# A change to a kernel

A Trainium2 kernel in raw Bass. Each change is traced through the code before it is run; then its result is given, and at the end why.

## The inputs

From the reference program:

~~~python
D_MODEL = 1024
BATCH = 1
SEQ = 256
DEPTH = 1
N_META = 16
POOL_WIDTH = D_MODEL // 2
POOL_WINDOWS = (2, 4, 8, 16)
POOL_GROUP = POOL_WIDTH // len(POOL_WINDOWS)
N_HEADS = 8
HEAD_DIM = 64
ATTN_WIDTH = N_HEADS * HEAD_DIM
Q_BLOCK = 128
RMS_EPS = 1e-6
IN_SIZES = (POOL_WIDTH, POOL_WIDTH, ATTN_WIDTH, ATTN_WIDTH, ATTN_WIDTH, ATTN_WIDTH, N_HEADS, D_MODEL, D_MODEL)
N_IN = 2 * POOL_WIDTH + 4 * ATTN_WIDTH + N_HEADS + 2 * D_MODEL
DEPTH_2 = 2
CHUNK = 64
EPS = 1e-6
N_A_LAYERS = DEPTH_2 // 2
N_B_LAYERS = DEPTH_2 - N_A_LAYERS
A_HEADS = 6
A_HEAD_DIM = 128
A_WIDTH = A_HEADS * A_HEAD_DIM
CONV_K = 4
B_HEADS = 6
QK_NOPE = 128
QK_ROPE = 64
V_HEAD = 128
Q_LORA = 256
KV_LORA = 256
B_WIDTH = B_HEADS * V_HEAD
ROPE_THETA = 10000.0
N_MEM = 256
MEM_HEADS = 4
MEM_HEAD_DIM = 64
MEM_WIDTH = MEM_HEADS * MEM_HEAD_DIM
D_FF = 2816
MIX_WIDTH = A_WIDTH + MEM_WIDTH
A_IN = 4 * A_WIDTH + 2 * A_HEADS + MEM_WIDTH
B_IN = Q_LORA + MEM_WIDTH
_drawn_inputs = setup_inputs
def setup_inputs(seed=0):
    out = dict(first_inputs(seed))
    for name, value in second_inputs(seed + 1).items():
        if name != "x":
            out[name + "_2"] = value
    return out
def setup_inputs(seed=0):
    import zlib
    import numpy as np
    out = dict(_drawn_inputs(seed))
    spreads = {}
    factors = {'norm_g': 4.756,
     'ffn1_norm_2': 4.481,
     'mix_norm_2': 3.507,
     'ffn2_norm_2': 5.605,
     'mem_norm_2': 8.0,
     'a_out_norm_2': 5.469,
     'b_q_norm_2': 8.0,
     'kv_in_norm_2': 8.0,
     'kv_lat_norm_2': 8.0,
     'final_norm_2': 2.814}
    for name, (base, spread) in spreads.items():
        noise = np.random.default_rng([zlib.crc32(name.encode()), seed]).standard_normal(out[name].shape)
        drawn = base * np.exp(spread * noise) if base else spread * noise
        out[name] = __import__('jax').numpy.asarray(drawn.astype(out[name].dtype))
    for name, factor in factors.items():
        out[name] = (out[name] * factor).astype(out[name].dtype)
    return out
~~~

## The kernel

This version passes the check below. Parts that the changes do not touch are left out, as marked.

~~~python
from contextlib import ExitStack
import numpy as np
import concourse.bass as bass
from concourse import mybir
F32 = mybir.dt.float32
F32R = mybir.dt.float32r
I32 = mybir.dt.int32
ALU = mybir.AluOpType
ACT = mybir.ActivationFunctionType
AX = mybir.AxisListType
P = 128
D = 1024
KC = D // P
SEQ = 256
META = 16
TOK = META + SEQ
# ... lines 17 to 19 left out
DH, DK = 6, 128
# ... lines 21 to 44 left out
RING = 4
UNIT = 11 * P
# ... lines 47 to 64 left out
def in_tile(t):
    return FIRST_TILE["in_a"] + (t if t < 3 else t + 1)
# ... lines 67 to 76 left out
C_CONV = C_POOL + 4
C_OUTG = C_CONV + 72
# ... lines 79 to 83 left out
C_INV = C_ALOG + 1
N_PARAM = C_INV + 1
LEVELS, GROUPS = 7, 2
K_ID = 0
K_ONE = K_ID + P
# ... lines 89 to 100 left out
FORGET, MEM_A, MEM_B, MLA, HEADS = 0, 8, 12, 16, 22
# ... lines 102 to 110 left out
def outputs_before(a):
    return (min(a, MLA) - MEM_A) // 2 + max(a - MLA, 0)
def program(nc, dram, out):
    with ExitStack() as ctx:
        def place(name, at, shape, dtype=F32):
            return (nc.alloc_sbuf_tensor_at(name, list(shape), dtype, offset=at),
                    (at + int(np.prod(shape[1:])) * 4 + 31) // 32 * 32)
        x, at = place("x", (nc.sbuf_base + 31) // 32 * 32, [P, KC, SEQ])
        xg, at = place("xg", at, [P, 2, KC, TOK], F32R)
        xg_hi, xg_lo = xg[:, 0], xg[:, 1]
        at_raw = at
        raw, at = place("raw", at, [P, RAW, 2, UNIT])
        w_hi, at = place("w_hi", at, [P, RING, UNIT], F32R)
        w_lo, at = place("w_lo", at, [P, RING, UNIT], F32R)
        acc, at = place("acc", at, [P, TOK])
        sq, at = place("sq", at, [P, 2, TOK])
        root, at = place("root", at, [P, TOK])
        rstd, at = place("rstd", at, [P, TOK])
        rstd_mem, at = place("rstd_mem", at, [P, SEQ])
        par, at = place("par", at, [P, N_PARAM])
        const, at = place("const", at, [P, N_CONST])
        mem_k, at = place("mem_k", at, [P, 2, 2, SEQ])
        mem_v, at = place("mem_v", at, [P, 2, 2, SEQ])
        scaled, _ = place("scaled", at - 4 * 4 * 2 * SEQ, [P, KC, SEQ])
# ... lines 135 to 141 stand in the diff
        mix_end = at
        spread_r, _ = place("spread_r", at, [P, 2, P])
        gate_n, at = place("gate_n", at, [P, 2, SEQ])
        gate_s, at = place("gate_s", at, [P, 2, SEQ])
        hid, at_kv = place("hid", at, [P, 2, SEQ])
        xk_hi, at = place("xk_hi", at_kv, [P, KC, SEQ], F32R)
        xk_lo, at = place("xk_lo", at, [P, KC, SEQ], F32R)
        assert at <= nc.sbuf_usable_end
        c_kv, at = place("c_kv", free0 + 10 * 4 * SEQ, [P, 2, SEQ])
        c_hi, at = place("c_hi", at, [P, 2, SEQ], F32R)
        c_lo, at = place("c_lo", at, [P, 2, SEQ], F32R)
        rot_k, at = place("rot_k", at, [P, 2, SEQ])
        k_nope, at = place("k_nope", at_kv, [P, 6, SEQ])
        k_rope, at = place("k_rope", at, [P, 2, SEQ])
        v_mla, at = place("v_mla", at, [P, 2, 6 * P])
        assert at <= nc.sbuf_usable_end
        qz, at_k1 = place("qz", free0, [P, 8, SEQ])
        k1, at = place("k1", at_k1, [P, 4, TOK])
        v1, at = place("v1", at, [P, 2, 4, 192])
        v_meta, at = place("v_meta", at, [P, 512])
        v_turn, at = place("v_turn", at, [P, 64])
        s_meta, at = place("s_meta", at, [P, 2, P])
        pt1, at = place("pt1", at, [P, 640])
        z_attn, at_z = place("z_attn", at, [P, 4, SEQ])
        turns4, _ = place("turns4", at, [P, 4, SEQ])
        z_pool, at_u = place("z_pool", at_z, [P, 4, SEQ])
        u1, at = place("u1", at_u, [P, 4, TOK])
# ... lines 169 to 171 left out
        y1, at = place("y1", at_y, [P, 4, SEQ])
        assert at <= nc.sbuf_usable_end
        x0, at = place("x0", at_g, [P, KC, TOK])
        wf = par[:, 0:184]
        wf_hi, at = place("wf_hi", at, [P, 184], F32R)
        wf_lo, at = place("wf_lo", at, [P, 184], F32R)
        assert at <= at_m
        s1, at = place("s1", at_g, [P, 8, N_MASK1])
        pool_tmp, at = place("pool_tmp", at, [P, 2, TOK])
        assert at <= at_m
        sq_in, _ = place("sq_in", at_m, [P, KC, TOK])
        cb, at = place("cb", at_m, [P, 8, TOK])
        bias, at = place("bias", at, [P, 2, N_MASK1])
        assert at <= nc.sbuf_usable_end
        lf, at = place("lf", at_z, [8, SEQ + META])
        lf2, at = place("lf2", at, [8, SEQ + META])
        c8, at = place("c8", at, [8, TOK])
        assert at <= at_u
        pos, at = place("pos", at_u, [P, SEQ], I32)
        ang, at = place("ang", at, [P, SEQ])
        turn, at = place("turn", at, [P, SEQ])
        assert at <= at_u + 4 * 4 * TOK
        pool_hi, at = place("pool_hi", free0, [P, 4, SEQ], F32R)
        pool_lo, at = place("pool_lo", at, [P, 4, SEQ], F32R)
        assert at <= at_k1
        y_hi, at = place("y_hi", at_u, [P, 8, SEQ], F32R)
        assert at <= at_g
        y_lo, at = place("y_lo", at_k1, [P, 8, SEQ], F32R)
        mem_hi, at = place("mem_hi", at_g, [P, KC, SEQ], F32R)
        mem_lo, at = place("mem_lo", at, [P, KC, SEQ], F32R)
        gated, at = place("gated", at_z, [P, 2, 512])
        merged, at = place("merged", at_y, [P, 2, SEQ])
        kqv, at = place("kqv", free0, [P, 18, SEQ])
        gate_a, at = place("gate_a", at, [P, DH, SEQ])
        qm_a, at_w = place("qm_a", at, [P, 2, SEQ])
        cx, at = place("cx", at_w, [P, 2, SEQ + 4])
        cy, at = place("cy", at, [P, 2, SEQ])
        csq, at_b = place("csq", at, [P, 4, SEQ])
        inv_x, at = place("inv_x", at_w, [P, GROUPS, 3, P])
# ... lines 211 to 220 stand in the diff
        om_a, _ = place("om_a", at_s, [P, 2, SEQ])
        spread, at_d = place("spread", at, [P, DH, SEQ])
        p_a, at_p = place("p_a", at, [P, 2, 512])
        pt_a, at_p = place("pt_a", at_p, [P, 512])
        assert at_p <= at_d
        dec, at = place("dec", at_d, [P, DH, SEQ])
        at_n = at + DH * SEQ * 4
        inv_f, at = place("inv_f", at_d, [P, GROUPS, 3, P])
# ... lines 229 to 235 stand in the diff
        a_t, at = place("a_t", at_a, [P, 2 * DH, P])
        assert at <= nc.sbuf_usable_end
        wba, at = place("wba", at_a, [P, 394])
        wba_hi, at = place("wba_hi", at, [P, 394], F32R)
        wba_lo, at = place("wba_lo", at, [P, 394], F32R)
        assert at <= nc.sbuf_usable_end
        tails = [at_raw + (i * UNIT + KC * P) * 4 for i in range(2 * RAW)]
        k_dec = [place(f"k_dec{i}", tails[i], [P, 3, P])[0] for i in range(2)]
        triangles = [place(f"triangles{i}", tails[2 + i], [P, n, P])[0] for i, n in enumerate((3, 3, 2))]
        cat_hi_a, at = place("cat_hi_a", free0, [P, 8, SEQ], F32R)
        cat_lo_a, at = place("cat_lo_a", at, [P, 8, SEQ], F32R)
        lat, at = place("lat", free0, [P, 2, SEQ])
        lat_hi, at = place("lat_hi", at, [P, 2, SEQ], F32R)
        lat_lo, at = place("lat_lo", at, [P, 2, SEQ], F32R)
        rot_s, at_s = place("rot_s", at, [P, 3, SEQ])
        qsq, _ = place("qsq", at, [P, 2, SEQ])
        cat_lo_b, at = place("cat_lo_b", at_s, [P, 8, SEQ], F32R)
        s_b, at = place("s_b", at, [P, 2, 512])
        pt_b, at = place("pt_b", at, [P, 512])
        qm_b, at = place("qm_b", at, [P, MEMH, SEQ])
        sq_b, _ = place("sq_b", at, [P, KC, SEQ])
        q_nope, at = place("q_nope", at, [P, 6, SEQ])
        q_rope, at = place("q_rope", at, [P, 3, SEQ])
        q_raw, _ = place("q_raw", at, [P, 3, SEQ])
        cat_hi_b, at = place("cat_hi_b", at, [P, 8, SEQ], F32R)
        assert at <= mix_end
        eps_c, one_c, half_c = small[:, 0:1], small[:, 1:2], small[:, 2:3]
# ... lines 263 to 266 left out
        ba_col = cols[:, 0:76].rearrange("p (c r) -> p c r", c=2)
        b_col, g_col = ba_col[:, :, 0:6], ba_col[:, :, 32:38]
        sums = cols[:, 80:104].rearrange("p (c h) -> p c h", c=2)
# ... lines 270 to 276 stand in the diff
            return ctx.enter_context(nc.semaphore(name))
# ... lines 278 to 280 left out
        evac = sem("evac")
        par_in, x_in, mem_in, pos_in, wba_in, const_in, mask_in = (
            sem(n) for n in ("par_in", "x_in", "mem_in", "pos_in", "wba_in", "const_in", "mask_in"))
# ... lines 284 to 289 left out
        xk_half, xk_ready = sem("xk_half"), sem("xk_ready")
# ... lines 291 to 297 stand in the diff
        scores_ready, rowmax_ready, exp_ready = sem("scores_ready"), sem("rowmax_ready"), sem("exp_ready")
        probs_ready, pt_ready, pt_copied = sem("probs_ready"), sem("pt_ready"), sem("pt_copied")
        heads_done, o_copied = sem("heads_done"), sem("o_copied")
# ... lines 301 to 315 left out
        gate_silu, tap_done = sem("gate_silu"), sem("tap_done")
# ... lines 317 to 319 left out
        rows_out, spread_in, last_ready, sums_ready, root_done, kv_ready, late_ready, vt_done, kt_done = (
# ... lines 321 to 333 stand in the diff
        scaled_ready, out_ready, stored = sem("scaled_ready"), sem("out_ready"), sem("stored")
        spread_ready, rows_ready = sem("spread_ready"), sem("rows_ready")
        ident = const[:, K_ID:K_ID + P]
        ones = const[:, K_ONE:K_ONE + P]
# ... lines 338 to 342 left out
        def piece(tensor, u, b, n=1):
            return tensor[:, u % RING, b * P:(b + n) * P]
# ... lines 345 to 355 left out
        def probs_t(a):
            return {"forget": pt1, "mem_a": pt_a}.get(kind(a), pt_b)
# ... lines 358 to 360 left out
        def joined_halves(which, t, i=0):
            return which != "b2" or t >= 2 or not isinstance(i, int)
        def chunks_of(j):
# ... lines 364 to 371 stand in the diff
            return main[3 - 3 * g]
# ... lines 373 to 376 left out
        def by_three(bank):
            return bank[:, 0:3 * P].rearrange("p (h n) -> p h n", h=3)
# ... lines 379 to 385 left out
        rec = (main[1], main[2], main[3], main[0])
# ... lines 387 to 395 left out
        def _(sp):
# ... lines 397 to 411 left out
            for j in range(2):
                half = slice(KC // 2 * j, KC // 2 * (j + 1))
# ... lines 414 to 432 left out
        def _(act):
            local = [0]
            def link(ins):
                local[0] += 1
                ins.then_inc(act_chain, 1)
                act.wait_ge(act_chain, local[0])
# ... lines 439 to 447 left out
            def slot(u, off=0):
                if u + RING < 2 * SLABS:
                    split_hi(u + RING, off)
# ... lines 451 to 490 left out
            for i in range(2):
                half = slice(i * KC * P // 2, (i + 1) * KC * P // 2)
                act.activation(w_hi[:, 0, half], raw[:, 0, 0, half], ACT.Copy).then_inc((half_hi, hi_ready)[i], 1)
            for u in range(1, RING + 2):
                if u < 3:
                    rows = slice((u - 1) * KC // 2, u * KC // 2)
                    act.activation(sq_in[:, rows, :], x0[:, rows, :], ACT.Square).then_inc(sq_ready, u)
# ... lines 498 to 500 left out
            for u in range(40):
# ... lines 502 to 509 left out
                if u == POOL_AT:
                    act.wait_ge(pool_taken, 4)
                    act.activation(y_hi[:, 0:4, :], y1[:, :, :], ACT.Copy).then_inc(y_hi_ready, 1)
                if 0 <= a - 1 < MEM_A:
                    copy_pt(a - 1)
                if u == 2:
                    act.wait_ge(f_ready, 1)
# ... lines 517 to 524 stand in the diff
                    act.wait_ge(ang_ready, 2)
# ... lines 526 to 539 left out
                if u == 22:
                    act.wait_ge(pt_ready, 9)
                    act.activation(pt1[:, 384:640], side[1][:, 0:256], ACT.Copy).then_inc(pt_copied, 1)
                    act.wait_ge(scores_ready, 8)
                    act.dma_start(mem_x[:, :, :], dram["mem"]).then_inc(mem_in, 16)
                if u == 23:
                    act.wait_ge(pooled_ready, 4)
                    act.activation(pool_hi[:, :, :], pooled[:, :, :], ACT.Copy).then_inc(pool_hi_ready, 1)
# ... lines 548 to 585 left out
            def residual(m, t, c, name, i, per):
                act.wait_ge(evac, t + m + 1 + i * per)
                row = m if isinstance(i, int) else i * per + m
# ... lines 589 to 595 left out
            def ffn(which):
# ... lines 597 to 607 left out
                def up(t, i=0):
# ... lines 609 to 623 left out
                    row = t if isinstance(i, int) else i * 4 + t
# ... lines 625 to 729 left out
            def copy_packed(g, level):
                act.wait_ge(first_ready, 2 * level - 1 + g)
                act.activation(inv_f[:, g, :, :], by_three(packed(g)), ACT.Copy).then_inc(f_copied, 1)
            for level in range(1, LEVELS):
                for g in range(GROUPS):
                    copy_packed(g, level)
                for g in range(GROUPS):
                    act.wait_ge(x_ready, 2 * level - 1 + g)
                    act.activation(inv_x[:, g, :, :], by_three(product(g)), ACT.Copy).then_inc(x_copied, 1)
            exps(MEM_A)
            for g in range(GROUPS):
                copy_packed(g, LEVELS)
# ... lines 742 to 782 stand in the diff
            root_of("kv", SEQ)
# ... lines 784 to 791 left out
            for t, tile in enumerate((FIRST_TILE["gu_b0"], FIRST_TILE["gu_b0_up"])):
# ... lines 793 to 796 left out
                act.activation(gate_s[:, t, :], gate_n[:, t, :], ACT.Silu).then_inc(silu_ready, 1)
                slot(u0 + 2 * t + 1)
                act.wait_ge(hid_ready, f * FT + t + 1)
                act.activation(h_hi[:, t, :], hid[:, t, :], ACT.Copy).then_inc(h_hi_ready, 1)
                if t == 0:
                    act.wait_ge(lat_done, 2)
                    act.activation(c_hi[:, :, :], c_kv[:, :, :], ACT.Copy).then_inc(lat_hi_ready, 1)
# ... lines 804 to 828 left out
            r0, out0 = first_unit("w_qrope"), first_unit("w_out_b")
# ... lines 830 to 883 left out
        def _(dve):
            local = [0]
            def link(ins):
                local[0] += 1
                ins.then_inc(dve_chain, 1)
                dve.wait_ge(dve_chain, local[0])
            def low(dst, src, hi):
                return dve.tensor_tensor(dst, src, hi.bitcast(F32), ALU.subtract)
# ... lines 892 to 897 left out
            def slot(u, off=0):
                if u + RING - 1 < 2 * SLABS:
                    split_lo(u + RING - 1, off)
            def unit_done(u, off=0):
                dve.wait_ge(unit_used, u + 1 + off)
# ... lines 903 to 990 left out
            def taken(dst, t, scale, rows=P, c=0):
                n = 1
                for s in dst.shape[1:]:
                    n *= s
                return dve.tensor_tensor(dst, main[t % 4][0:rows, c:c + n], scale, ALU.mult)
# ... lines 996 to 1241 left out
            def grams(h):
                bank = gram_bank(h)
                dve.wait_ge(decay_ready, h // 3 + 1)
                dve.wait_ge(gram, h + 1)
                for c in range(2):
                    dve.scalar_tensor_tensor(n_lo[:, h, c, :], bank[:, c * P:(c + 1) * P], k_rate[:, c, h:h + 1],
                                             dec[:, h, c * P:(c + 1) * P], ALU.mult, ALU.mult)
                dve.tensor_tensor(a_t[:, 2 * h:2 * h + 2, :], bank[:, SEQ:2 * SEQ].rearrange("p (c n) -> p c n", c=2),
                                  dec[:, h, :].rearrange("p (c n) -> p c n", c=2), ALU.mult).then_inc(n_ready, 1)
            def pack(g):
                dve.wait_ge(turned, g + 1)
                both = n_lo[:, heads_of(g), 0, :]
                dve.copy_predicated(both, causal.bitcast(I32).unsqueeze(1).to_broadcast([P, 3, P]),
                                    by_three(turn_bank(g))).then_inc(second_ready, 1)
                dve.wait_ge(second_ready, g + 1)
                dve.tensor_tensor(inv_c[:, g, :, :], both, level_mask(0), ALU.mult).then_inc(c_first, 1)
            def first_factor(g, level):
                dst = inv_d[:, g, :, :] if level < LEVELS else d_t[:, heads_of(g), 0, :]
                dve.wait_ge(joined, 2 * level - 1 + g)
                dve.tensor_tensor(dst, by_three(packed(g)), triangle(level), ALU.mult).then_inc(first_ready, 1)
# ... lines 1262 to 1265 left out
            def convolve(t, taps):
                for j in taps:
                    ins = dve.scalar_tensor_tensor(cy[:, t % 2, :], cx[:, t % 2, j:j + SEQ],
                                                   par[:, C_CONV + 4 * t + j:C_CONV + 4 * t + j + 1],
# ... lines 1270 to 1272 left out
                    elif j == 1:
# ... lines 1274 to 1280 stand in the diff
                    dve.wait_ge(evac, BA_TILE + 1)
                    dve.tensor_scalar(sp1[32:38, :], ba[32:38, :], par[32:38, C_DT:C_DT + 1], None, ALU.add)\
                       .then_inc(ba_dve, 1)
                unit_done(u0 + t)
                if t < 18:
                    if t >= 2:
                        dve.wait_ge(conv_done, t - 1)
                    taken(cx[:, t % 2, 3:3 + SEQ], in_tile(t), rstd[:, 0:SEQ]).then_inc(evac, 1)
                else:
                    taken(qm_a[:, t - 18, :] if t < 20 else gate_a[:, t - 20, :], in_tile(t),
                          rstd[:, 0:SEQ]).then_inc(evac, 1)
# ... lines 1292 to 1308 left out
                if t == 10:
# ... lines 1310 to 1312 left out
                    dve.reciprocal(b_col, b_col).then_inc(col_copied, 1)
# ... lines 1314 to 1325 left out
                if t == 16:
# ... lines 1327 to 1331 left out
                    dve.tensor_scalar(q_eps, sums[:, :, 6:12], EPS * DK, None, ALU.mult)
                    link(dve.tensor_tensor(k_neg, k_rate, e_g, ALU.mult))
                    dve.tensor_scalar(k_neg, k_neg, -1.0, None, ALU.mult)
# ... lines 1335 to 1351 stand in the diff
                        first_factor(g, level)
# ... lines 1353 to 1359 left out
            def by_heads(dst, bank, j, seen):
                dve.wait_ge(rec_pe, seen)
                dve.tensor_copy(dst[:, 3 * j:3 * j + 3], bank[:, 0:3 * P].rearrange("p (h n) -> p h n", h=3))\
                   .then_inc(rec_dve, 1)
# ... lines 1364 to 1367 left out
            for j in range(2):
# ... lines 1369 to 1375 stand in the diff
                for h in range(3 * j, 3 * j + 3):
# ... lines 1377 to 1415 stand in the diff
            t0, u0 = FIRST_TILE["lat"], first_unit("w_lat")
            slot(u0)
            make_rstd("kv", rstd, SEQ)
            begin_norm("kvlat")
            unit_done(u0)
            taken(c_kv[:, 0, :], t0, rstd[:, 0:SEQ]).then_inc(evac, 1)
            slot(u0 + 1)
            unit_done(u0 + 1)
            taken(c_kv[:, 1, :], t0 + 1, rstd[:, 0:SEQ]).then_inc(evac, 1)
# ... lines 1425 to 1430 left out
            taken(rot_k[:, 0, :], t0, rstd[:, 0:SEQ]).then_inc(evac, 1)
            u0, f = first_unit("w_gu_b0"), FFNS.index("b1")
            for t, tile in enumerate((FIRST_TILE["gu_b0"], FIRST_TILE["gu_b0_up"])):
                unit_done(u0 + 2 * t)
                taken(gate_n[:, t, :], tile, rstd[:, 0:SEQ]).then_inc(evac, 1)
# ... lines 1436 to 1506 left out
            r0, out0 = first_unit("w_qrope"), first_unit("w_out_b")
# ... lines 1508 to 1592 left out
        def _(gp):
            done = 0
            def link(ins):
                nonlocal done
                done += 1
                ins.then_inc(pool_chain, 1)
                gp.wait_ge(pool_chain, done)
# ... lines 1600 to 1657 left out
            gp.wait_ge(consts_set, 3)
            half = half_c.to_broadcast([P, 12]).rearrange("p (c h) -> p c h", c=2)
            gp.wait_ge(sums_ready, 1)
            gp.tensor_tensor(k_root, sums[:, :, 0:6], half, ALU.pow).then_inc(root_done, 1)
            for h in range(DH):
                gp.wait_ge(n_ready, h + 1)
                gp.tensor_tensor(a_t[:, 2 * h:2 * h + 2, :], a_t[:, 2 * h:2 * h + 2, :],
                                 causal.unsqueeze(1).to_broadcast([P, 2, P]), ALU.mult).then_inc(a_masked, 1)
            gp.wait_ge(late_ready, 1)
            gp.wait_ge(gram, DH)
# ... lines 1668 to 1670 left out
            for level in range(1, LEVELS):
                for g in range(GROUPS):
# ... lines 1673 to 1675 left out
                    else:
# ... lines 1677 to 1682 stand in the diff
            gp.wait_ge(evac, FIRST_TILE["in_b"] + 1)
# ... lines 1684 to 1687 left out
            gp.tensor_tensor(q_scale, q_var_c, half_c.to_broadcast([P, 2]), ALU.pow).then_inc(q_scaled, 1)
        @block.tensor
        def _(pe):
            def bank_of(t, off=0):
                if t >= 4:
                    pe.wait_ge(evac, t - 3 + off)
                return main[t % 4]
            def triple(dst, a_hi, a_lo, b_hi, b_lo, first, last):
                pe.matmul(dst, a_hi, b_hi, start=first, stop=False)
                pe.matmul(dst, a_lo, b_hi, start=False, stop=False)
                return pe.matmul(dst, a_hi, b_lo, start=False, stop=last)
            def unit_begin(u, off=0):
                pe.wait_ge(lo_ready, u + 1 + off)
            def unit_end(ins):
                ins.then_inc(unit_used, 1)
# ... lines 1703 to 1709 left out
            xs_hi, xs_lo = xg_hi[:, :, 0:SEQ], xg_lo[:, :, 0:SEQ]
# ... lines 1711 to 1963 left out
            def mix_out(name, hi, lo, ready):
                order = sorted(range(KC), key=lambda k: ready[k])
                for m in range(KC):
                    u, bank = first_unit("w_" + name) + m, bank_of(FIRST_TILE[name] + m)
                    unit_begin(u)
                    for n, k in enumerate(order):
                        if m == 0:
                            pe.wait_ge(cat_ready, ready[k])
# ... lines 1972 to 1986 left out
            def first_level(g):
                pe.wait_ge(evac, in_tile(22 + g) + 1)
# ... lines 1989 to 1995 stand in the diff
                if t == 2:
                    bank = bank_of(BA_TILE)
                    pe.wait_ge(small_lo, 2)
                    for k in range(KC):
                        w = slice(k * 38, k * 38 + P)
                        ins = triple(bank[:, 0:SEQ], wba_hi[:, w], wba_lo[:, w], xs_hi[:, k], xs_lo[:, k],
# ... lines 2002 to 2013 left out
                if t == 9:
                    pe.wait_ge(ba_dve, 2)
                    for c in range(2):
                        ins = pe.transpose(side[2][:, 38 * c:38 * (c + 1)], ba[:, c * P:(c + 1) * P],
                                           ident[0:38, 0:38])
                    ins.then_inc(ba_t, 1)
                if t == 13:
                    pe.wait_ge(csilu, 6)
                    for j in range(2):
                        if j == 1:
                            pe.wait_ge(col_copied, 3)
# ... lines 2025 to 2032 stand in the diff
                    elif h == 1:
# ... lines 2034 to 2043 left out
                if t in (19, 21, 23):
# ... lines 2045 to 2049 left out
                        pe.wait_ge(vt_done, j)
                    for i in range(4):
# ... lines 2052 to 2075 stand in the diff
                        pe.wait_ge(vt_done, 3)
# ... lines 2077 to 2088 left out
            def each(banks, parts, waits):
                for j in range(2):
                    for sem_, value in waits[j]:
                        pe.wait_ge(sem_, value)
                    for h in range(3 * j, 3 * j + 3):
                        dst = banks[j][:, (h - 3 * j) * P:(h - 3 * j + 1) * P]
# ... lines 2095 to 2101 stand in the diff
            for g in range(GROUPS):
# ... lines 2103 to 2105 left out
            turn_probs(MEM_A)
# ... lines 2107 to 2113 stand in the diff
                 (((rec_dve, 1),), ((rec_dve, 2),)))
# ... lines 2115 to 2117 left out
            each(rec[0:2], [(lambda h: d_t[:, h, 1, :], lambda h: rhs1[:, h, :])],
                 (((rec_dve, 7),), ((rec_dve, 10),)))
# ... lines 2120 to 2163 stand in the diff
                    ins = out_rows(m, (2 * j, 2 * j + 1))
                    if j == 2:
                        unit_end(ins)
            for m in range(3, KC):
                unit_begin(out0 + m)
                bank = bank_of(tile0 + m)
# ... lines 2170 to 2249 left out
            out0 = first_unit("w_out_b")
# ... lines 2251 to 2396 left out
    for which, gu, down in (("a1", v["ffn1_w_gu_2"][0], v["ffn1_w_down_2"][0]),
                            ("a2", v["ffn2_w_gu_2"][0], v["ffn2_w_down_2"][0]),
                            ("b1", v["ffn1_w_gu_2"][1], v["ffn1_w_down_2"][1]),
                            ("b2", v["ffn2_w_gu_2"][1], v["ffn2_w_down_2"][1])):
# ... lines 2401 to 2436 left out
    par = np.zeros((P, N_PARAM), np.float32)
# ... lines 2438 to 2477 left out
~~~

## The check

Each version is built for the chip and then run in the instruction-level simulator with its race detector on. The run must end, and the outputs must be finite and agree with the reference within bounds. A version can fail by a data race, a semaphore race, a deadlock, NaN or inf, wrong values, a read of memory that it has not written, or a refusal by the build. The simulator fills memory that was never written with NaN and refuses most reads of bytes that still belong to an earlier tile.

## Change 1, to the kernel above

~~~diff
--- before.py
+++ after.py
@@ -135,7 +135,6 @@
         cos, at = place("cos", at, [P, SEQ])
         sin, at = place("sin", at, [P, SEQ])
         small, at = place("small", at, [P, 96])
-        ident_r, at = place("ident_r", at, [24, 24], F32R)
         free0 = at
         h_both, at = place("h_both", free0, [P, 2, FT, SEQ], F32R)
         h_hi, h_lo = h_both[:, 0], h_both[:, 1]
@@ -211,10 +210,8 @@
         inv_c, at = place("inv_c", at, [P, GROUPS, 3, P])
         rhs1, at_l = place("rhs1", at_w, [P, DH, P])
         vn1, at_l = place("vn1", at_l, [P, DH, P])
-        rows_lo, at_l = place("rows_lo", at_l, [24, SEQ], F32R)
         assert max(at, at_l) <= at_b
         ba, at_c = place("ba", at_b, [38, SEQ])
-        rows_hi, _ = place("rows_hi", at_b, [24, SEQ], F32R)
         cols, at_s = place("cols", at_c, [P, 256])
         sp1, at = place("sp1", at_s, [38, SEQ])
         sp2, at = place("sp2", at, [38, SEQ])
@@ -229,7 +226,7 @@
         inv_d, at = place("inv_d", at, [P, GROUPS, 3, P])
         d_t, at = place("d_t", at, [P, DH, 2, P])
         assert at <= at_n
-        o_a, _ = place("o_a", at_d, [P, DH, SEQ])
+        o_t, _ = place("o_t", at_d, [P, 2, DH, P])
         n_lo, at_a = place("n_lo", at_n, [P, DH, 2, P])
         state, at = place("state", at_n, [P, DH, P])
         vn0, at = place("vn0", at, [P, DH, P])
@@ -270,7 +267,8 @@
         k_rate, k_root, kv_scale, k_neg, e_g, q_eps, o_sum = (
             cols[:, a:a + 12].rearrange("p (c h) -> p c h", c=2) for a in (104, 116, 128, 140, 152, 164, 208))
         g_last = cols[:, 184:190]
-        o_inv = cols[:, 220:232]
+        o_inv = cols[:, 220:232].rearrange("p (c h) -> p c h", c=2)
+        o_square = cols[:, 232:244].rearrange("p (c h) -> p c h", c=2)
         main = [ctx.enter_context(nc.psum_tensor(f"main{i}", [P, 512], F32)) for i in range(4)]
         side = [ctx.enter_context(nc.psum_tensor(f"side{i}", [P, 512], F32)) for i in range(4)]
         def sem(name):
@@ -291,7 +289,7 @@
         k_taken, v_taken = sem("k_taken"), sem("v_taken")
         ss_ready, root_ready, rstd_ready = sem("ss_ready"), sem("root_ready"), sem("rstd_ready")
         dve_chain, act_chain, pool_chain = sem("dve_chain"), sem("act_chain"), sem("pool_chain")
-        consts_set, ident_ready = sem("consts_set"), sem("ident_ready")
+        consts_set = sem("consts_set")
         small_hi, small_lo, extra_done = sem("small_hi"), sem("small_lo"), sem("extra_done")
         col_ready, col_copied = sem("col_ready"), sem("col_copied")
         f_ready, f_act, c_ready = sem("f_ready"), sem("f_act"), sem("c_ready")
@@ -321,13 +319,15 @@
             sem(n) for n in ("rows_out", "spread_in", "last_ready", "sums_ready", "root_done", "kv_ready",
                              "late_ready", "vt_done", "kt_done"))
         o_root_done, o_inv_ready = sem("o_root_done"), sem("o_inv_ready")
+        o_reduced = sem("o_reduced")
         turned_v, turned_k = sem("turned_v"), sem("turned_k")
         c_masked, x_ready, x_copied, joined, f_copied, first_ready, turned, second_ready = (
             sem(n) for n in ("c_masked", "x_ready", "x_copied", "joined", "f_copied", "first_ready", "turned",
                              "second_ready"))
         c_first, triangles_in, q_decayed = sem("c_first"), sem("triangles_in"), sem("q_decayed")
         rec_pe, rec_act, rec_dve = sem("rec_pe"), sem("rec_act"), sem("rec_dve")
-        og_pe, og_act, og_dve = sem("og_pe"), sem("og_act"), sem("og_dve")
+        o_squared, o_summed, o_early, o_turned, o_gated = (
+            sem(n) for n in ("o_squared", "o_summed", "o_early", "o_turned", "o_gated"))
         cat_hi_ready, cat_ready = sem("cat_hi_ready"), sem("cat_ready")
         lat_done, lat_hi_ready, lat_ready = sem("lat_done"), sem("lat_hi_ready"), sem("lat_ready")
         rope_ready = sem("rope_ready")
@@ -364,8 +364,8 @@
             return [0, 1] if j == 0 else [j + 1] if j < KC - 1 else []
         def pool_tile(g):
             return side[g // 2][:, g % 2 * SEQ:(g % 2 + 1) * SEQ]
-        def scale_bank(j):
-            return side[j]
+        def turned_bank(j):
+            return (side[0], side[3], side[1])[j]
         def gram_bank(h):
             return (side[3], side[1], side[0])[h % 3]
         def packed(g):
@@ -517,8 +517,6 @@
                     link(act.activation(lf2[:, :], lf[:, :], ACT.Abs))
                     link(act.activation(lf2[:, :], lf2[:, :], ACT.Exp, scale=-1.0))
                     act.activation(lf2[:, :], lf2[:, :], ACT.Ln, bias=one_c[0:8, :]).then_inc(f_act, 1)
-                    act.wait_ge(const_in, 16)
-                    act.activation(ident_r[:, :], ident[0:24, 0:24], ACT.Copy).then_inc(ident_ready, 1)
                 if u == 10:
                     act.wait_ge(ang_ready, 1)
                     act.activation(cos[:, :], ang[:, :], ACT.Sin).then_inc(trig, 1)
@@ -742,41 +740,47 @@
             def new_values(dst, j, seen):
                 act.wait_ge(rec_pe, seen)
                 act.activation(dst[:, 3 * j:3 * j + 3, :], rec[j][:, 0:3 * P], ACT.Copy).then_inc(rec_act, 1)
-            def square_outputs(c):
-                o_c = o_a[:, :, c * P:(c + 1) * P]
+            def square_outputs(c, j):
+                heads = slice(3 * j, 3 * j + 3)
                 if c == 0:
-                    for j in range(2):
-                        ins = act.activation(k_dec[j][:, :, :], o_c[:, 3 * j:3 * j + 3, :], ACT.Square)
+                    act.wait_ge(rec_dve, 3 + j)
+                    ins = act.activation(k_dec[j][:, :, :], o_t[:, 0, heads, :], ACT.Square)
                 else:
-                    ins = act.activation(rhs1[:, :, :], o_c, ACT.Square)
-                ins.then_inc(og_act, 1)
+                    act.wait_ge(rec_pe, 11 + j)
+                    ins = act.activation(rhs1[:, heads, :], by_three(rec[2 + j]), ACT.Square)
+                ins.then_inc(o_squared, 1)
             new_values(vn0, 0, 1)
             new_values(vn0, 1, 2)
-            slot(u0 + 25)
             exps(MEM_A + 1)
             copy_pt(MEM_A)
-            act.wait_ge(rec_dve, 4)
-            square_outputs(0)
+            for j in range(2):
+                square_outputs(0, j)
             exps(MEM_A + 2)
             copy_pt(MEM_A + 1)
             new_values(vn1, 0, 9)
             new_values(vn1, 1, 10)
             exps(MEM_A + 3)
             copy_pt(MEM_A + 2)
-            act.wait_ge(rec_dve, 12)
-            square_outputs(1)
+            act.activation(root[:, 0:1], one_c, ACT.Sqrt, bias=eps_c)
+            for j in range(2):
+                square_outputs(1, j)
+            act.wait_ge(o_summed, 2)
+            act.activation(o_inv[:, 1, :], o_sum[:, 1, :], ACT.Sqrt).then_inc(o_root_done, 1)
             copy_pt(MEM_A + 3)
+            def gate(j):
+                pair = slice(2 * j, 2 * j + 2)
+                act.activation(gate_a[:, pair, :], gate_a[:, pair, :], ACT.Silu).then_inc(gate_silu, 1)
+            gate(0)
             act.wait_ge(o_copied, outputs_before(MEM_B))
             act.activation(cat_hi_a[:, 6:8, :], om_a[:, :, :], ACT.Copy).then_inc(cat_hi_ready, 1)
-            act.wait_ge(og_dve, 1)
-            act.activation(o_inv, cols[:, 208:220], ACT.Sqrt).then_inc(o_root_done, 1)
+            gate(1)
+            slot(u0 + 25)
             act.wait_ge(evac, in_tile(25) + 1)
             for j in range(3):
-                pair = slice(2 * j, 2 * j + 2)
-                act.activation(gate_a[:, pair, :], gate_a[:, pair, :], ACT.Silu).then_inc(gate_silu, 1)
-            for j in range(3):
-                act.wait_ge(og_dve, 2 + 2 * (j + 1))
-                act.activation(cat_hi_a[:, 2 * j:2 * j + 2, :], o_a[:, 2 * j:2 * j + 2, :], ACT.Copy)\
+                if j == 1:
+                    gate(2)
+                act.wait_ge(o_gated, j + 1)
+                act.activation(cat_hi_a[:, 2 * j:2 * j + 2, :], gate_a[:, 2 * j:2 * j + 2, :], ACT.Copy)\
                    .then_inc(cat_hi_ready, 1)
             mix_out("out_a", "ffn_a2")
             ffn("a2")
@@ -1274,7 +1278,7 @@
                         link(ins)
                     else:
                         ins.then_inc(tap_done, 1)
-            for t in range(26):
+            for t in range(25):
                 if t == 3:
                     dve.wait_ge(extra_done, 2)
                     taken(ba[:, :], BA_TILE, rstd[0:38, 0:SEQ], 38).then_inc(evac, 1)
@@ -1335,17 +1339,15 @@
                 if t == 18:
                     dve.wait_ge(root_done, 1)
                     dve.tensor_tensor(kv_scale, k_root, b_col, ALU.mult).then_inc(kv_ready, 1)
-                if t >= 18 and t - 18 < DH:
-                    grams(t - 18)
-                if t in (23, 24):
-                    pack(t - 23)
-                if t == 24:
+                if 18 <= t < 21:
+                    grams(2 * (t - 18))
+                    grams(2 * (t - 18) + 1)
+                if t in (21, 22):
+                    pack(t - 21)
+                if t == 23:
                     dve.wait_ge(triangles_in, 3 * 16)
                     for g in range(GROUPS):
                         first_factor(g, 1)
-            def split_rows(n):
-                link(dve.tensor_copy(rows_hi[0:n, :], side[3][0:n, 256:512]))
-                return low(rows_lo[0:n, :], side[3][0:n, 256:512], rows_hi[0:n, :])
             for level in range(1, LEVELS):
                 if level > 1:
                     for g in range(GROUPS):
@@ -1369,7 +1371,7 @@
                 by_heads(state, rec[2 + j], j, 3 + j)
             normalise(MEM_A + 1)
             for j in range(2):
-                by_heads(o_a[:, :, 0:P], rec[j], j, 5 + j)
+                by_heads(o_t[:, 0], rec[j], j, 5 + j)
             row_maxima(MEM_A + 2)
             for j in range(2):
                 dve.wait_ge(rec_pe, 7 + j)
@@ -1377,39 +1379,50 @@
                     dve.scalar_tensor_tensor(rhs1[:, h, :], rec[2 + j][:, (h - 3 * j) * P:(h - 3 * j + 1) * P],
                                              k_neg[:, 1, h:h + 1], kqv[:, 12 + h, P:SEQ], ALU.mult, ALU.add)\
                        .then_inc(rec_dve, 1)
+            def sum_outputs(c):
+                for j in range(2):
+                    dve.wait_ge(o_squared, 2 * c + j + 1)
+                    squares = rhs1[:, 3 * j:3 * j + 3, :] if c else k_dec[j][:, :, :]
+                    ins = dve.tensor_reduce(o_square[:, c, 3 * j:3 * j + 3], squares, AX.X, ALU.add)
+                    ins.then_inc(o_reduced, 1)
+                dve.wait_ge(o_reduced, 2 * c + 2)
+                dve.scalar_tensor_tensor(o_sum[:, c, :], o_square[:, c, :], 1.0 / DK, q_eps[:, c, :], ALU.mult, ALU.add)\
+                   .then_inc(o_summed, 1)
             normalise(MEM_A + 2)
             row_maxima(MEM_A + 3)
+            sum_outputs(0)
             slot(u0 + 24)
             take_output(om_a[:, 0, :], MEM_A + 1)
             normalise(MEM_A + 3)
             slot(u0 + 25)
+            sum_outputs(1)
+            dve.wait_ge(o_root_done, 1)
+            dve.reciprocal(o_inv[:, 1, :], o_inv[:, 1, :]).then_inc(o_inv_ready, 1)
+            dve.wait_ge(o_inv_ready, 2)
             for j in range(2):
-                by_heads(o_a[:, :, P:SEQ], rec[2 + j], j, 11 + j)
+                heads = slice(3 * j, 3 * j + 3)
+                dve.tensor_tensor(o_t[:, 1, heads, :], by_three(rec[2 + j]),
+                                  o_inv[:, 1, heads].unsqueeze(2).to_broadcast([P, 3, P]), ALU.mult).then_inc(rec_dve, 1)
             take_output(om_a[:, 1, :], MEM_A + 3)
+            def gated_output(j):
+                pair = gate_a[:, 2 * j:2 * j + 2, :]
+                dve.wait_ge(o_turned, j + 1)
+                dve.wait_ge(gate_silu, j + 1)
+                dve.scalar_tensor_tensor(pair, turned_bank(j)[:, :].rearrange("p (h n) -> p h n", h=2),
+                                         par[:, C_OUTG:C_OUTG + 1], pair, ALU.mult, ALU.mult).then_inc(o_gated, 1)
+            def output_lo(j):
+                dve.wait_ge(cat_hi_ready, 2 + j)
+                low(cat_lo_a[:, 2 * j:2 * j + 2, :], gate_a[:, 2 * j:2 * j + 2, :], cat_hi_a[:, 2 * j:2 * j + 2, :])\
+                    .then_inc(cat_ready, 1)
+            gated_output(0)
             dve.wait_ge(cat_hi_ready, 1)
             low(cat_lo_a[:, 6:8, :], om_a[:, :, :], cat_hi_a[:, 6:8, :]).then_inc(cat_ready, 1)
-            dve.wait_ge(og_pe, 1)
-            dve.scalar_tensor_tensor(o_sum, side[3][:, 0:12].rearrange("p (c h) -> p c h", c=2), 1.0 / DK, q_eps,
-                                     ALU.mult, ALU.add).then_inc(og_dve, 1)
-            dve.wait_ge(o_root_done, 1)
-            dve.reciprocal(o_inv, o_inv).then_inc(o_inv_ready, 1)
-            dve.wait_ge(og_pe, 2)
-            split_rows(6).then_inc(og_dve, 1)
-            def output_lo(j):
-                dve.wait_ge(cat_hi_ready, 2 + j)
-                low(cat_lo_a[:, 2 * j:2 * j + 2, :], o_a[:, 2 * j:2 * j + 2, :], cat_hi_a[:, 2 * j:2 * j + 2, :])\
-                    .then_inc(cat_ready, 1)
-            for j in range(3):
-                pair = o_a[:, 2 * j:2 * j + 2, :]
-                dve.wait_ge(og_pe, 3 + j)
-                dve.scalar_tensor_tensor(pair, pair, par[:, C_OUTG:C_OUTG + 1],
-                                         scale_bank(j)[:, :].rearrange("p (h n) -> p h n", h=2), ALU.mult, ALU.mult)\
-                   .then_inc(og_dve, 1)
-                if j > 0:
-                    output_lo(j - 1)
-                dve.wait_ge(gate_silu, j + 1)
-                dve.wait_ge(og_dve, 3 + 2 * j)
-                dve.tensor_tensor(pair, pair, gate_a[:, 2 * j:2 * j + 2, :], ALU.mult).then_inc(og_dve, 1)
+            unit_done(u0 + 25)
+            taken(gate_a[:, 5, :], in_tile(25), rstd[:, 0:SEQ]).then_inc(evac, 1)
+            gated_output(1)
+            output_lo(0)
+            gated_output(2)
+            output_lo(1)
             output_lo(2)
             mix_out("out_a", "ffn_a2")
             ffn("a2")
@@ -1677,6 +1690,11 @@
                         gp.wait_ge(x_ready, 2 * (level - 1) - 1 + g)
                     gp.tensor_tensor(inv_c[:, g, :, :], n_lo[:, heads_of(g), 0, :], level_mask(level), ALU.mult)\
                       .then_inc(c_masked, 1)
+            gp.wait_ge(o_summed, 1)
+            gp.tensor_tensor(o_inv[:, 0, :], o_sum[:, 0, :], half[:, 0, :], ALU.pow).then_inc(o_inv_ready, 1)
+            gp.wait_ge(o_inv_ready, 1)
+            gp.tensor_tensor(o_t[:, 0], o_t[:, 0], o_inv[:, 0, :].unsqueeze(2).to_broadcast([P, DH, P]),
+                             ALU.mult).then_inc(o_early, 1)
             gp.wait_ge(evac, FIRST_TILE["krope"] + 1)
             gp.memset(k_rope[64:P, 0, :], 0.0).then_inc(cleared, 1)
             gp.memset(k_rope[0:64, 1, :], 0.0).then_inc(cleared, 1)
@@ -1989,7 +2007,7 @@
                 pe.matmul(by_three(packed(g)), ident, ident.unsqueeze(1).to_broadcast([P, 3, P]), start=True, stop=True)
                 pe.wait_ge(c_first, g + 1)
                 three(packed(g), lambda i: inv_c[:, g, i, :], lambda i: ident, False).then_inc(joined, 1)
-            for t in range(25):
+            for t in range(24):
                 project(u0 + t, bank_of(in_tile(t))[:, 0:SEQ], xs_hi, xs_lo, 0, XG0["mix_a"] if t == 0 else None)
                 if t == 0:
                     norm_sum("mix_a")
@@ -2025,8 +2043,7 @@
                         for i in range(3):
                             ins = pe.transpose(side[1 + j][:, i * P:(i + 1) * P], kqv[:, 3 * j + i, 0:P], ident)
                         ins.then_inc(turned_k, 1)
-                if t >= 17 and t - 17 < DH:
-                    h = t - 17
+                for h in {17: (0,), 18: (1, 2), 19: (3,), 20: (4, 5)}.get(t, ()):
                     bank = gram_bank(h)
                     if h == 0:
                         pe.wait_ge(sums_ready, 1)
@@ -2052,24 +2069,19 @@
                         ins = pe.transpose(side[2][:, i * P:(i + 1) * P],
                                            kqv[:, 12 + 2 * j + i // 2, i % 2 * P:(i % 2 + 1) * P], ident)
                     ins.then_inc(turned_v, 1)
-                if t == 22:
+                if t == 21:
                     pe.wait_ge(n_ready, 4)
                     turn(0, lambda i: n_lo[:, i, 1, :], turn_bank(0))
-                if t == 24:
+                if t == 22:
                     pe.wait_ge(n_ready, 6)
                     turn(1, lambda i: n_lo[:, i, 1, :], turn_bank(1))
-            unit_begin(u0 + 25)
+            unit_begin(u0 + 24)
             for k in range(KC):
                 if k in (0, KC // 2):
                     first_level(k // (KC // 2))
-                ins = triple(bank_of(in_tile(25))[:, 0:SEQ], piece(w_hi, u0 + 25, k), piece(w_lo, u0 + 25, k),
+                ins = triple(bank_of(in_tile(24))[:, 0:SEQ], piece(w_hi, u0 + 24, k), piece(w_lo, u0 + 24, k),
                              xs_hi[:, k], xs_lo[:, k], k == 0, k == KC - 1)
             unit_end(ins)
-            def along_rows(dst, row, n=24):
-                pick = ident_r[0:n, row:row + 1].to_broadcast([n, P])
-                pe.matmul(dst, pick, rows_hi[0:n, :], start=True, stop=False)
-                return pe.matmul(dst, pick, rows_lo[0:n, :], start=False, stop=True)
-            pe.wait_ge(ident_ready, 1)
             for level in range(1, LEVELS):
                 for g in range(GROUPS):
                     if level == 1 and g == 1:
@@ -2095,7 +2107,7 @@
                         for n, (lhs, rhs) in enumerate(parts):
                             ins = pe.matmul(dst, lhs(h), rhs(h), start=n == 0, stop=n == len(parts) - 1)
                     ins.then_inc(rec_pe, 1)
-            pe.wait_ge(evac, in_tile(25) + 1)
+            pe.wait_ge(evac, in_tile(24) + 1)
             pe.wait_ge(exp_ready, 2 * (MEM_A + 1))
             each(rec[0:2], [(lambda h: d_t[:, h, 0, :], lambda h: kqv[:, 12 + h, 0:P])],
                  (((first_ready, 2 * LEVELS - 1),), ((first_ready, 2 * LEVELS),)))
@@ -2107,7 +2119,7 @@
             pe.wait_ge(second_ready, 2 * LEVELS + 2)
             each(rec[2:4], [(lambda h: k_dec[h // 3][:, h % 3, :], lambda h: vn0[:, h, :])],
                  (((rec_act, 1),), ((rec_act, 2),)))
-            each(rec[0:2], [(lambda h: vn0[:, h, :], lambda h: a_t[:, 2 * h, :])],
+            each(rec[0:2], [(lambda h: a_t[:, 2 * h, :], lambda h: vn0[:, h, :])],
                  (((a_masked, 3),), ((a_masked, DH),)))
             scores(MEM_A + 2)
             each(rec[2:4], [(lambda h: kqv[:, h, P:SEQ], lambda h: state[:, h, :])],
@@ -2120,44 +2132,40 @@
             outputs(MEM_A + 1)
             turn_probs(MEM_A + 2)
             pe.wait_ge(q_decayed, 1)
-            each(rec[2:4], [(lambda h: vn1[:, h, :], lambda h: a_t[:, 2 * h + 1, :]),
-                             (lambda h: state[:, h, :], lambda h: kqv[:, 6 + h, P:SEQ])],
+            each(rec[2:4], [(lambda h: a_t[:, 2 * h + 1, :], lambda h: vn1[:, h, :]),
+                             (lambda h: kqv[:, 6 + h, P:SEQ], lambda h: state[:, h, :])],
                  (((rec_act, 3),), ((rec_act, 4),)))
+            def last_gate(ks):
+                for k in ks:
+                    ins = triple(main[in_tile(25) % 4][:, 0:SEQ], piece(w_hi, u0 + 25, k), piece(w_lo, u0 + 25, k),
+                                 xs_hi[:, k], xs_lo[:, k], k == 0, k == KC - 1)
+                return ins
             outputs(MEM_A + 2)
             turn_probs(MEM_A + 3)
+            unit_begin(u0 + 25)
+            last_gate(range(KC // 2))
             outputs(MEM_A + 3)
-            for c in range(2):
-                pe.wait_ge(og_act, c + 1)
-                for h in range(DH):
-                    squares = rhs1[:, h, :] if c else k_dec[h // 3][:, h % 3, :]
-                    ins = pe.matmul(side[3][:, c * DH + h:c * DH + h + 1], squares, ones[:, 0:1],
-                                    start=True, stop=True)
-            ins.then_inc(og_pe, 1)
+            pe.wait_ge(o_early, 1)
+            for j in range(3):
+                if j < 2:
+                    pe.wait_ge(rec_dve, 11 + j)
+                for h in (2 * j, 2 * j + 1):
+                    for c in range(2):
+                        at_c = h % 2 * SEQ + c * P
+                        ins = pe.transpose(turned_bank(j)[:, at_c:at_c + P], o_t[:, c, h, :], ident)
+                ins.then_inc(o_turned, 1)
+            unit_end(last_gate(range(KC // 2, KC)))
             out0, tile0 = first_unit("w_out_a"), FIRST_TILE["out_a"]
             def out_rows(m, ks):
                 for k in ks:
                     ins = triple(out_bank[m][:, 0:SEQ], piece(w_hi, out0 + m, k), piece(w_lo, out0 + m, k),
                                  cat_hi_a[:, k], cat_lo_a[:, k], k == 6, k == 5)
                 return ins
-            pe.wait_ge(rec_dve, 12)
             out_bank = [bank_of(tile0 + m) for m in range(3)]
             pe.wait_ge(cat_ready, 1)
-            unit_begin(out0)
-            out_rows(0, (6, 7))
-            pe.wait_ge(o_inv_ready, 1)
-            for c in range(2):
-                ins = pe.transpose(side[3][0:6, 256 + c * P:256 + (c + 1) * P], cols[:, 220 + 6 * c:226 + 6 * c], ident)
-            ins.then_inc(og_pe, 1)
-            unit_begin(out0 + 1)
-            out_rows(1, (6, 7))
-            pe.wait_ge(og_dve, 2)
-            pe.wait_ge(o_copied, outputs_before(MEM_B))
-            for j in range(3):
-                bank = scale_bank(j)
-                along_rows(bank[:, 0:SEQ], 2 * j, 6)
-                along_rows(bank[:, SEQ:2 * SEQ], 2 * j + 1, 6).then_inc(og_pe, 1)
-            unit_begin(out0 + 2)
-            out_rows(2, (6, 7))
+            for m in range(3):
+                unit_begin(out0 + m)
+                out_rows(m, (6, 7))
             for j in range(3):
                 pe.wait_ge(cat_ready, 2 + j)
                 for m in range(3):
~~~

### Trace

1. The diff in order.
 - `ident_r`, `rows_lo`, `rows_hi` go; `o_a` becomes `o_t` [P,2,6,128] at `at_d`; `o_inv` is reshaped; `o_square` is cols 232:244.
 - Semaphores: `ident_ready`, `og_*` go; `o_reduced`, `o_squared`, `o_summed`, `o_early`, `o_turned`, `o_gated` come. `scale_bank` becomes `turned_bank` = side[0], side[3], side[1].
 - ScalarE: squares split by group, a warm-up Sqrt into `root`, Sqrt only for chunk 1, gates earlier, `slot(u0 + 25)` later.
 - VectorE: input loop of 25 trips, two grams per trip for t=18..20, packs at 21 and 22, `sum_outputs`, chunk 1 scaled from PSUM, tile 25 taken late.
 - GpSimd: pow for chunk 0 into `o_inv`, then scaling of `o_t[:, 0]`.
 - TensorE: loop of 24, unit 24 interleaved with `first_level`, swapped output operands, `last_gate`, transposes of `o_t`, simpler `out_rows` order.

2. Space. `o_t` takes 2*6*128*4 = 6144 bytes, as `o_a` did. `inv_f` is 3072 bytes at `at_d`, and with `inv_d` behind it the two fill the same 6144 bytes; `d_t` stays clear. The other placements shrink. `o_square` lies within the 256 columns and overlaps no printed column range; lines 263 to 266 are left out.

3. Does moving the grams close a cycle? TensorE computes h=0 at t=17, 1 and 2 at t=18, 3 at t=19, 4 and 5 at t=20. VectorE takes 0,1 at t=18, 2,3 at t=19, 4,5 at t=20. Reusing the bank of h-3 for h=5 needs `n_ready` 3, which comes at VectorE trip 19, before TensorE's t=20 grams are needed. `turn(0)` waits `n_ready` 4 (VectorE trip 19), `turn(1)` waits 6 (trip 20). `pack(0)` at trip 21 and `pack(1)` at trip 22 each need a turn made in the same TensorE trip. No cycle shows. The gram and `turn_bank` lines are partly left out.

4. Main banks. `first_level(g)` waits for tile 22+g before writing `packed(g)` = main[3], main[0], so tiles 22 and 23 occupy main[3] and main[0], tile 24 main[1], tile 25 main[2]. `last_gate` writes main[2] = `rec[1]`. Its last reader is `new_values(vn1, 1, 10)`, which gives `rec_act` 4; TensorE waits for that in the last `each(rec[2:4], ...)`, ahead of `last_gate`. It also stays off main[3] and main[0], which ScalarE and VectorE are reading. Opening the accumulation in one half and finishing it later is sound: the transposes go to side banks, so no `first_mm` clears main[2]. By the Trainium skill's PSUM page the zero region is one bank. Closed.

5. `rec_dve` counts: state gives 1 and 2, `by_heads(o_t[:, 0], ...)` 3 and 4, the six `rhs1` instructions 5 to 10, the scaled chunk 1 gives 11 and 12. ScalarE waits `3 + j`, TensorE waits `11 + j`. They agree. `k_dec` is overwritten after `rec_pe` 5, later in TensorE's order than its state matmuls. `rhs1` is overwritten by squares after `rec_pe` 11, later than its use at 9 and 10. Closed.

6. Mathematics. `matmul(a_t, vn)` gives `a_t.T @ vn`, tokens on partitions; `q.T @ state` has the same layout. Squares reduced along X give one value per token and head, matching `q_eps[:, c, :]`. `half_c` is the exponent that makes `k_root`, so pow gives the inverse root while chunk 1 uses Sqrt and reciprocal. After the transpose the partition is the head dimension, right for `C_OUTG` and `gate_a`. Values are consistent.

7. Operands. The pow and the `o_t[:, 0]` product on GpSimd are wholly in SBUF. VectorE's chunk 1 product has one PSUM tensor; `gated_output` has one PSUM tensor, one SBUF tensor and a pointer scalar. Legal by the PSUM page's one-PSUM-tensor rule for VectorE.

8. Side banks. The removed `pe.wait_ge(o_copied, outputs_before(MEM_B))` used to stand before the writes to side[0..2]. The new transposes use 0, 3 and 1, never 2. The banks of `scores`, `turn_probs` and `outputs` are on left-out lines, so this is not decided on the page.

9. Ring and queues. ScalarE's `slot(u0 + 25)` prepares u0+29 and needs unit u0+25 finished. TensorE finishes it after `o_early` and `rec_dve` 12, neither of which needs ScalarE beyond `o_root_done`, already issued. VectorE's `unit_done(u0 + 25)` comes after `gated_output(0)` and the `om_a` low part, whose inputs `gate(0)` and `cat_hi_ready` 1 come before ScalarE's slot. TensorE then waits `cat_ready` 1, given before `unit_done`. No cycle.

10. `o_inv_ready`. The printed increments are now two, from two engines:
 - GpSimd: `gp.tensor_tensor(o_inv[:, 0, :], ..., ALU.pow).then_inc(o_inv_ready, 1)`
 - VectorE: `dve.reciprocal(o_inv[:, 1, :], ...).then_inc(o_inv_ready, 1)`

 The waits: `gp.wait_ge(o_inv_ready, 1)` and `dve.wait_ge(o_inv_ready, 2)`. The wait for 2 needs both increments. Can the GpSimd wait for 1 be met by the VectorE increment alone?

11. Follow what precedes the reciprocal. VectorE waits `o_root_done` 1; ScalarE's Sqrt waits `o_summed` 2; that comes from VectorE after `o_squared` 4; those squares wait `rec_pe` 11 and 12; TensorE issued those matmuls after `q_decayed` and `rec_act` 3 and 4. None of these printed waits names the pow or `o_early`. TensorE waits for `o_early` only later, before the transposes, and VectorE needs `o_turned` only in `gated_output`, after the reciprocal. The pow is ordered only after `o_summed` 1, so a late GpSimd leaves both increments concurrent.

12. Consequence. With the pow in flight and the reciprocal done, the semaphore reads 1, GpSimd's wait passes, and its product may read `o_inv[:, 0, :]` before the pow has written it. The GPSIMD page of the Trainium skill says that Pool program order is no barrier between cores. Each core would read its own 16 partitions here, yet the kernel relies on this wait for its same-engine dependency. Whatever the timing, a wait for 1 with two unordered increments is ambiguous. In likely timing the pow is long done first, so values would come out right; a detector that judges by order would still object.

13. The other new counters have one producer each: `o_summed`, `o_squared`, `o_reduced` (2 and 4), `o_early`, `o_turned`, `o_gated`. The warm-up write to `root[:, 0:1]` falls after `rstd` was used for the input tiles.

14. Weighing. Layout, counts, banks and queue order hold where printed. The one fault found is `o_inv_ready`, raised by both GpSimd and VectorE with GpSimd waiting for 1, on every schedule an ambiguous wait. The side banks are a lesser, undecided risk. The forecast is a semaphore race.

Verdict before the run: it fails with a semaphore race (chance of passing: 14 in 100).

### Result

The version failed with a semaphore race.

~~~text
SemaphoreRace: DVE (I-4582) increments semaphore 216:o_inv_ready from 1 to 2 and is not ordered after Pool (I-6618)'s wait for it >= 1, which can be met by Pool (I-6616) (incremented it to 1) and also by this update: on hardware the wait may pass after either.
~~~

## Trying a fix

Steps 10 to 12 found it: DVE I-4582, the `reciprocal`, can raise `o_inv_ready` unordered after Pool's wait for 1, meant for the pow, I-6616. The repair gives the pow Pool's own `link` count and leaves `o_inv_ready` to VectorE, whose wait becomes 1.

~~~diff
--- before.py
+++ after.py
@@ -1399,5 +1399,5 @@
             dve.wait_ge(o_root_done, 1)
             dve.reciprocal(o_inv[:, 1, :], o_inv[:, 1, :]).then_inc(o_inv_ready, 1)
-            dve.wait_ge(o_inv_ready, 2)
+            dve.wait_ge(o_inv_ready, 1)
             for j in range(2):
                 heads = slice(3 * j, 3 * j + 3)
@@ -1692,6 +1692,5 @@
                       .then_inc(c_masked, 1)
             gp.wait_ge(o_summed, 1)
-            gp.tensor_tensor(o_inv[:, 0, :], o_sum[:, 0, :], half[:, 0, :], ALU.pow).then_inc(o_inv_ready, 1)
-            gp.wait_ge(o_inv_ready, 1)
+            link(gp.tensor_tensor(o_inv[:, 0, :], o_sum[:, 0, :], half[:, 0, :], ALU.pow))
             gp.tensor_tensor(o_t[:, 0], o_t[:, 0], o_inv[:, 0, :].unsqueeze(2).to_broadcast([P, DH, P]),
                              ALU.mult).then_inc(o_early, 1)
~~~

Each wait now counts increments of its own engine only, and `link` keeps the pow ahead of the product. VectorE reads only chunk 1 of `o_inv`, so it loses no needed order; TensorE still waits for `o_early`. The risks are a left-out use of `pool_chain` that breaks its running count, and a hidden fault in the side banks, whose old `o_copied` wait is gone. Both look less likely than a pass. Chance of passing: 80 in 100.

The patched version passed the check.

The run confirms that the patch removes the race and that no further fault shows behind it in the simulator; the patched version was not run on a chip. It cures the fault and gives up no part of the change. VectorE even loses a wait for the pow that its product did not need. The pow could instead raise `o_early`, with GpSimd waiting for 1 before its product and TensorE for 2; that was not run. The two hunks were tested only together.

## Why change 1 failed

The rule, from the simulator's semaphore check: an increment that a wait for at least a count did not count is safe when it is ordered after the wait, or after the increments that the wait counted. The reciprocal is ordered after neither the wait nor the pow. Before the change, the printed lines had only the reciprocal raise `o_inv_ready`, and only once, so a wait for 1 had no other increment that could meet it.

Harm on a chip is unclear. An early pass would release the `o_t[:, 0]` product before the pow completes. All its operands start at partition 0, so each Q7 core reads only the part of `o_inv[:, 0, :]` that it wrote itself. The GPSIMD page names a stale read across different cores. Not run.

The trace in hindsight. Steps 10 and 11 decided it: two producers, GpSimd's wait for 1, and no path from that wait to the reciprocal.

Step 13 is false where it says the write to `root[:, 0:1]` "falls after `rstd` was used for the input tiles". Tile 25 is taken with `rstd[:, 0:SEQ]` after `o_root_done`, which ScalarE raises after that warm-up. It is harmless, because `root` and `rstd` are separate buffers.

Step 4's bank of each tile, step 6's sign of `half_c` and step 3's gram and `turn_bank` waits rest partly on left-out lines. Step 8 left the side banks open. The patched version keeps the same transposes and bank order, so its pass settles that doubt, and the cycles of steps 3 and 9, for the simulator only.

To carry over. When a change gives an existing semaphore a second producing engine, check for each wait below the total whether the other engine's increment is ordered after that wait or after the increments that it counts; if it is ordered after neither and can meet the wait in their place, separate semaphores, an added wait that orders them, or raising the wait to the total where that closes no cycle can cure it.
